# Layer-1 feed-forward: how the hidden-activation sums for the down projection are queued and when the queue starts

A Trainium2 kernel in Tile, reviewed for correctness before it was run.

## The reference

~~~python
import math
import jax, jax.numpy as jnp
from jax import lax
import numpy as np
D_MODEL = 1024
BATCH = 1
SEQ = 512
DEPTH = 2
N_MIXERS = 2
N_POOL_LAYERS = (DEPTH + 1) // 2
N_ATTN_LAYERS = DEPTH // 2
ALPHA = (2.0 * DEPTH) ** 0.25
BETA = (8.0 * DEPTH) ** -0.25
LN_EPS = 1e-5
POOL_WINDOWS = (2, 4, 8, 16)
N_GROUPS = len(POOL_WINDOWS)
GROUP_W = D_MODEL // N_GROUPS
HEAD_DIM = 64
N_HEADS = D_MODEL // (2 * HEAD_DIM)
V_DIM = 2 * HEAD_DIM
D_ATTN = N_HEADS * V_DIM
Q_BLOCK = 128
NUM_BUCKETS = 32
MAX_EXACT = NUM_BUCKETS // 2
MAX_DISTANCE = 128
D_FF = ((int(math.ceil(8 * D_MODEL / 3)) + 255) // 256) * 256
kernel_name = "hybrid_pool_diffattn_deepnorm"
def _layernorm(x, g, b):
    xf = x.astype(jnp.float32)
    mu = jnp.mean(xf, axis=-1, keepdims=True)
    var = jnp.mean(jnp.square(xf - mu), axis=-1, keepdims=True)
    y = (xf - mu) * lax.rsqrt(var + LN_EPS)
    return (y * g.astype(jnp.float32) + b.astype(jnp.float32)).astype(x.dtype)
def _multiscale_pool(x, w, scale):
    B, S, D = x.shape
    xg = x.astype(jnp.float32).reshape(B, S, N_GROUPS, GROUP_W)
    cs = jnp.pad(jnp.cumsum(xg, axis=1), ((0, 0), (1, 0), (0, 0), (0, 0)))
    t = jnp.arange(S)
    pooled = []
    for g, win in enumerate(POOL_WINDOWS):
        hi = cs[:, 1:, g]
        lo = jnp.pad(cs[:, :S + 1 - win, g], ((0, 0), (win - 1, 0), (0, 0)))
        cnt = jnp.minimum(t + 1, win).astype(jnp.float32)[None, :, None]
        pooled.append((hi - lo) / cnt)
    pooled = jnp.stack(pooled, axis=2)
    mixed = jnp.einsum('bsgc,gcd->bsgd', pooled - xg, w.astype(jnp.float32))
    return (mixed.reshape(B, S, D) * scale.astype(jnp.float32)).astype(x.dtype)
def _rel_bucket(rel):
    n = jnp.maximum(rel, 0)
    is_small = n < MAX_EXACT
    nf = jnp.maximum(n, 1).astype(jnp.float32)
    large = MAX_EXACT + (jnp.log(nf / MAX_EXACT) / math.log(MAX_DISTANCE / MAX_EXACT)
                         * (NUM_BUCKETS - MAX_EXACT)).astype(jnp.int32)
    large = jnp.minimum(large, NUM_BUCKETS - 1)
    return jnp.where(is_small, n, large)
def _diff_attention(x, w_qkv, w_o, lam_p, subln_g, rel_table, lambda_init):
    B, S, D = x.shape
    qkv = x @ w_qkv
    q, k, v = jnp.split(qkv, 3, axis=-1)
    q = q.reshape(B, S, N_HEADS, 2, HEAD_DIM).transpose(0, 2, 3, 1, 4)
    k = k.reshape(B, S, N_HEADS, 2, HEAD_DIM).transpose(0, 2, 3, 1, 4)
    v = v.reshape(B, S, N_HEADS, V_DIM).transpose(0, 2, 1, 3)
    lp = lam_p.astype(jnp.float32)
    lam = (jnp.exp(jnp.sum(lp[0] * lp[1])) - jnp.exp(jnp.sum(lp[2] * lp[3])) + lambda_init)
    sm_scale = HEAD_DIM ** -0.5
    outs = []
    for qb in range(S // Q_BLOCK):
        q0 = qb * Q_BLOCK
        kend = q0 + Q_BLOCK
        s = jnp.einsum('bhcqd,bhckd->bhcqk', q[:, :, :, q0:kend], k[:, :, :, :kend]).astype(jnp.float32) * sm_scale
        rel = (q0 + jnp.arange(Q_BLOCK))[:, None] - jnp.arange(kend)[None, :]
        bias = rel_table[_rel_bucket(rel)].astype(jnp.float32).transpose(2, 0, 1)
        s = jnp.where(rel >= 0, s + bias[None, :, None], -jnp.inf)
        p = jax.nn.softmax(s, axis=-1)
        a = p[:, :, 0] - lam * p[:, :, 1]
        outs.append(jnp.einsum('bhqk,bhkv->bhqv', a.astype(v.dtype), v[:, :, :kend]))
    o = jnp.concatenate(outs, axis=2).astype(jnp.float32)
    o = o * lax.rsqrt(jnp.mean(jnp.square(o), axis=-1, keepdims=True) + LN_EPS)
    o = o * subln_g.astype(jnp.float32) * (1.0 - lambda_init)
    o = o.transpose(0, 2, 1, 3).reshape(B, S, D_ATTN).astype(x.dtype)
    return o @ w_o
def _swiglu(x, w_gate, w_up, w_down):
    return (jax.nn.silu(x @ w_gate) * (x @ w_up)) @ w_down
def setup_inputs(seed: int = 0) -> dict:
    key = jax.random.key(seed)
    ks = jax.random.split(key, 20)
    f32 = jnp.float32
    nrm = lambda k, s: jax.random.normal(k, s, f32)
    x = nrm(ks[0], (BATCH, SEQ, D_MODEL))
    pool_w = nrm(ks[1], (N_POOL_LAYERS, N_GROUPS, GROUP_W, GROUP_W)) * (GROUP_W ** -0.5) * BETA
    pool_scale = 1.0 + 0.02 * nrm(ks[2], (N_POOL_LAYERS, D_MODEL))
    w_qk = nrm(ks[3], (N_ATTN_LAYERS, D_MODEL, 2 * D_ATTN)) * (D_MODEL ** -0.5)
    w_v = nrm(ks[4], (N_ATTN_LAYERS, D_MODEL, D_ATTN)) * (D_MODEL ** -0.5) * BETA
    w_qkv = jnp.concatenate([w_qk, w_v], axis=-1)
    w_o = nrm(ks[5], (N_ATTN_LAYERS, D_ATTN, D_MODEL)) * (D_ATTN ** -0.5) * BETA
    lam_p = 0.1 * nrm(ks[6], (N_ATTN_LAYERS, 4, HEAD_DIM))
    subln_g = 1.0 + 0.02 * nrm(ks[7], (N_ATTN_LAYERS, V_DIM))
    rel_table = 0.5 * nrm(ks[8], (NUM_BUCKETS, N_HEADS))
    w_gate = nrm(ks[9], (DEPTH, D_MODEL, D_FF)) * (D_MODEL ** -0.5) * BETA
    w_up = nrm(ks[10], (DEPTH, D_MODEL, D_FF)) * (D_MODEL ** -0.5) * BETA
    w_down = nrm(ks[11], (DEPTH, D_FF, D_MODEL)) * (D_FF ** -0.5) * BETA
    ln_mix_g = 1.0 + 0.02 * nrm(ks[12], (DEPTH, D_MODEL))
    ln_mix_b = 0.02 * nrm(ks[13], (DEPTH, D_MODEL))
    ln_ffn_g = 1.0 + 0.02 * nrm(ks[14], (DEPTH, D_MODEL))
    ln_ffn_b = 0.02 * nrm(ks[15], (DEPTH, D_MODEL))
    return {"x": x, "pool_w": pool_w, "pool_scale": pool_scale, "w_qkv": w_qkv, "w_o": w_o,
            "lam_p": lam_p, "subln_g": subln_g, "rel_table": rel_table, "w_gate": w_gate,
            "w_up": w_up, "w_down": w_down, "ln_mix_g": ln_mix_g, "ln_mix_b": ln_mix_b,
            "ln_ffn_g": ln_ffn_g, "ln_ffn_b": ln_ffn_b}
def reference(x, pool_w, pool_scale, w_qkv, w_o, lam_p, subln_g, rel_table, w_gate,
              w_up, w_down, ln_mix_g, ln_mix_b, ln_ffn_g, ln_ffn_b):
    for i in range(DEPTH):
        j = i // N_MIXERS
        if i % N_MIXERS == 0:
            h = _multiscale_pool(x, pool_w[j], pool_scale[j])
        else:
            lambda_init = 0.8 - 0.6 * math.exp(-0.3 * i)
            h = _diff_attention(x, w_qkv[j], w_o[j], lam_p[j], subln_g[j], rel_table, lambda_init)
        x = _layernorm(ALPHA * x + h, ln_mix_g[i], ln_mix_b[i])
        x = _layernorm(ALPHA * x + _swiglu(x, w_gate[i], w_up[i], w_down[i]), ln_ffn_g[i], ln_ffn_b[i])
    return x
_drawn_inputs = setup_inputs
def setup_inputs(seed=0):
    import zlib
    import numpy as np
    out = dict(_drawn_inputs(seed))
    spreads = {}
    factors = {'pool_scale': 8.0, 'subln_g': 8.0}
    for name, (base, spread) in spreads.items():
        noise = np.random.default_rng([zlib.crc32(name.encode()), seed]).standard_normal(out[name].shape)
        drawn = base * np.exp(spread * noise) if base else spread * noise
        out[name] = __import__('jax').numpy.asarray(drawn.astype(out[name].dtype))
    for name, factor in factors.items():
        out[name] = (out[name] * factor).astype(out[name].dtype)
    return out
~~~

## The kernel before

This version passed the check below.

Parts that the change does not touch are left out, as marked.

~~~python
import math
from contextlib import ExitStack
import numpy as np
import concourse.bass as bass
import concourse.tile as tile
from concourse import mybir
from concourse._compat import with_exitstack
from concourse.masks import make_identity
F32 = mybir.dt.float32
F32R = mybir.dt.float32r
BF16 = mybir.dt.bfloat16
AF = mybir.ActivationFunctionType
ALU = mybir.AluOpType
P = 128
S = 512
D = 1024
FF = 2816
DEPTH = 2
KB = D // P
SB = S // P
FB = FF // P
HEADS = 8
HD = 64
WINDOWS = (2, 4, 8, 16)
GW = D // 4
ALPHA = (2.0 * DEPTH) ** 0.25
EPS = 1e-5
LAMBDA_INIT = 0.8 - 0.6 * math.exp(-0.3 * 1)
NUM_BUCKETS = 32
MAX_EXACT = 16
MAX_DISTANCE = 128
MASKED = -1.0e30
LINE = 640
OFF = [0, 128, 384, 768]
AOFF = [896, 256, 640, 0]
AW = 1408
NSC = 1280
WARM = 6
WBUFS = 6
RAWS = 5
HALF = FB // 2
EXTRA = 8
OUTER = ("P1", "Q5", "P6", "Q3", "P2", "P7", "Q4")
DOWN = ("P1", "Q5", "P6", "Q3", "P7", "P2", "Q4")
SPLIT = tuple(tuple(range(k, HALF)) for k in (2, 0))
SPARE = 9
AHEAD = 2
GATE = ("P1", "Q5", "P6", "Q3", "P7", "P2", "Q4")
FIRST = [(k, p) for p in ("P1", "P2") for k in range(3)]
FIRST += [(k, "Q4") for k in range(3)]
FIRST += [(k, p) for p in ("Q5", "P6", "P7", "Q3") for k in range(3)]
PAIRS = [(0, 2), (2, 2), (4, 2), (6, 2), (8, 2), (10, 1)]
@with_exitstack
def trunk(ctx, tc, x, wall, pscale, lam_p, subln, table, lng, lnb, first, onehot, out):
    nc = tc.nc
    keep = ctx.enter_context(tc.tile_pool(name="keep", bufs=1))
    ps = ctx.enter_context(tc.tile_pool(name="ps", bufs=8, space=bass.MemoryType.PSUM))
    dram = ctx.enter_context(tc.tile_pool(name="dram", bufs=1, space=bass.MemoryType.DRAM))
    def bank(name):
        return ps.tile([P, 512], F32, tag="bank", name=name)
    xt = keep.tile([P, 2, 2, KB, 256], F32R, name="xt")
    def region(name):
        return keep.tile([P, 8192], F32R, tag="region", name=name)
    pooled = region("pooled").rearrange("p (i k t) -> p i k t", i=2, k=KB)
    ph, pl = pooled[:, 0], pooled[:, 1]
    def weight_pair(name):
        return tuple(
            keep.tile([P, 1024], F32R, tag=f"w{q}", name=f"{name}{q}", bufs=WBUFS) for q in "hl"
        )
    first_pair = weight_pair("pw0")
    res = keep.tile([P, SB, D], F32, name="res")
# ... lines 72 to 80 left out
    def fetch(upto):
        while fetched[0] < min(upto, total):
            c = fetched[0]
            raw = keep.tile([P, 1024], F32, tag="raw", name=f"raw{c}", bufs=RAWS)
            if c in sources and len(sources[c].shape) == 2:
                raws[c] = raw
                nc.sync.dma_start(out=raw, in_=sources[c])
# ... lines 88 to 104 left out
    def cast(upto):
        for c in range(divided[0], min(upto, total)):
            if c not in parts:
                fetch(c + RAWS)
                raw = raws[c]
# ... lines 110 to 126 left out
    ident = keep.tile([P, P], F32, name="ident")
    mhalf = keep.tile([P, 1], F32, name="mhalf")
    eps_t = keep.tile([P, 1], F32, name="eps_t")
    gbT = keep.tile([P, 2, 2 * DEPTH, KB], F32, name="gbT")
# ... lines 131 to 139 left out
    def load_gb(n, queue=nc.sync):
        gb = keep.tile([P, 2, D], F32, tag="gb", name=f"gb{n}")
# ... lines 142 to 148 left out
    def stat(n, s, d):
        if (n, s) not in stats:
            stats[n, s] = keep.tile([P, 2, 6], F32, tag="st", name=f"st{n}_{s}", bufs=4)
        nc.vector.bn_stats(stats[n, s][:, d, :], res[:, s, d * 512 : (d + 1) * 512])
    scales = {}
    def spread_of(n, s):
        mv = keep.tile([P, 2], F32, tag="mv", name=f"mv{n}_{s}", bufs=2)
        nc.vector.bn_aggr(mv, stats.pop((n, s)))
        rs = keep.tile([P, 1], F32, tag="rs", name=f"rs{n}_{s}", bufs=2)
# ... lines 158 to 164 left out
    def norm(n, s, done=None):
        if (n, s) not in scales:
            spread_of(n, s)
        mv, rs = scales.pop((n, s))
        z = res[:, s, :]
        if not done:
            nc.vector.tensor_scalar(
                z, z, scalar1=mv[:, 0:1], scalar2=rs, op0=ALU.subtract, op1=ALU.mult
# ... lines 173 to 200 left out
    def save_quarters():
        t = keep.tile([P, 2, 4, 256], F32, tag="gb", name=f"saved{len(gbs)}")
        for i in range(2):
            saved[0, i] = t[:, i]
    def turned_half(n, s, i, pt, y=None):
        own = y is not None
        if (s // 2, i) in saved:
            y = saved[s // 2, i][:, :, s % 2 * P : s % 2 * P + P]
        elif not own:
            y = keep.tile([P, 4, P], F32, tag="y", name=f"y{n}_{s}_{i}", bufs=2)
# ... lines 211 to 230 left out
    lines = dram.tile([HEADS, LINE], F32, name="lines")
    tsums = [dram.tile([4, len(PAIRS), P, 1024], F32, name=f"tsum{i}") for i in range(DEPTH)]
    gsum = dram.tile([3, 4, P, 1024], F32, name="gsum")
# ... lines 234 to 236 left out
    def gate_piece(k, p):
        b = gate_blocks(k)
        made = {"Q5": 0, "P6": 1, "P7": 2, "Q4": 3}
        return gsum[k, made[p]] if p in made else b[{"P1": 0, "P2": 3, "Q3": 2}[p]]
    def add_in_dram(dst, src):
        for j in range(2):
# ... lines 243 to 258 left out
    def sums_ahead():
        chains = []
        for k in range(3):
            g11, g12, g22, g21 = gate_blocks(k)
            chains.append(sums_of(g11, g12, g21, g22, *(gsum[k, m] for m in (0, 2, 3, 1))))
        for i in range(AHEAD):
            c = wall.shape[0] - FB + 4 * i
            chains.append(sums_of(*(wall[c + j] for j in range(4)), *(tsums[1][m, i] for m in range(4))))
        for i in range(0, len(chains), 2):
            for _ in zip(*chains[i : i + 2]):
                yield
    ctx.enter_context(tc.manual_schedule())
    with tc.tile_pool(name="pool", bufs=1) as pp:
        nc.scalar.preload_act_table_set("silu_and_others")
        scrow = pp.tile([1, D], F32, name="scrow")
        nc.scalar.dma_start(out=scrow, in_=pscale)
        d0 = pp.tile([16, 4, 16], F32, name="d0")
# ... lines 276 to 283 left out
        still = pp.tile([P, P], F32, name="still")
        nc.vector.memset(still, 0.0)
        pick = pp.tile([P, P], F32R, name="pick")
# ... lines 287 to 289 left out
        after = pp.tile([P, 144], F32, name="after")
# ... lines 291 to 299 left out
        srows = pp.tile([P, D], F32R, name="srows")
        for c in range(2):
            nc.gpsimd.memset(srows[:, c * 512 : (c + 1) * 512].bitcast(F32), 0.0)
        band = pp.tile([P, 4, 2 * P], F32, name="band")
# ... lines 304 to 306 left out
        tb = pp.tile([33, HEADS], F32, name="tb")
        nc.gpsimd.memset(tb, MASKED)
        lrows = pp.tile([2 * 2 * DEPTH * KB, P], F32, name="lrows")
# ... lines 310 to 314 left out
        oh_ = pp.tile([33, LINE], F32, name="oh_")
        nc.sync.dma_start(out=oh_, in_=onehot)
        fetch(3)
        edge = pp.tile([P, 4, 144], F32, name="edge")
# ... lines 319 to 339 left out
        scale = pp.tile([P, 512], F32, name="scale")
# ... lines 341 to 353 left out
        def pool_weights(c, between=lambda: None):
# ... lines 355 to 360 left out
            for cc in cols:
                nc.vector.tensor_tensor(l[:, cc], raw[:, cc], h[:, cc].bitcast(F32), op=ALU.subtract)
            pw.append((h, l))
            divided[0] += 1
        mm = nc.tensor.matmul
        def shares(half, s, source, a, b, o, first=False):
            for k in range(KB):
                g = k // 2
                c = (k % 2) * 256 + o
                mm(
                    made[half, g][:, c : c + b - a],
                    res[:, s, k * P : (k + 1) * P],
                    source[:, g, a:b],
                    start=first and k % 2 == 0,
                    stop=False,
                    skip_group_check=True,
# ... lines 377 to 386 left out
        def mixed(s, *ds):
            if s not in mixes:
                mixes[s] = [bank(f"mix{s}_{d}") for d in range(2)]
            acc = mixes[s]
# ... lines 391 to 423 left out
        tbh = pp.tile([33, HEADS], F32R, name="tbh")
        tbl = pp.tile([33, HEADS], F32R, name="tbl")
        ohr = pp.tile([33, LINE], F32R, name="ohr")
# ... lines 427 to 462 left out
        second = pp.tile([P, 4, P], F32, name="second")
# ... lines 464 to 483 left out
        line = pp.tile([HEADS, LINE], F32, name="line")
        far = pp.tile([HEADS, 1], F32, name="far")
# ... lines 486 to 493 left out
    ROWS = [slice(k, k + n) for k, n in PAIRS]
    def ffn(layer, late):
# ... lines 496 to 498 left out
        split_pairs = SPLIT[layer]
        early_sums = layer > 0
        c1 = c0 + 2 * FB + SPARE * layer
        w1 = c1 - (EXTRA + SPARE) * layer
        tt = nc.vector.tensor_tensor
        with tc.tile_pool(name=f"ffn{layer}", bufs=1) as fp:
            hid = fp.tile([P, FB, S], F32, name=f"hid{layer}")
# ... lines 506 to 508 left out
            ssum = dram.tile([P, 2, 2, HALF, 256], F32, name=f"ssum{layer}")
# ... lines 510 to 517 left out
            def fetch_item(j):
                p, i = items[j]
                w = 512 * PAIRS[i][1]
                t = keep.tile([P, 1024], F32, tag="raw", name=f"r{layer}_{j}", bufs=RAWS)[:, :w]
                src = {"P1": 0, "P2": 2, "Q3": 3}
                if p in src:
                    nc.sync.dma_start(out=t, in_=block(i, src[p]))
# ... lines 525 to 539 left out
            def step(kind, j):
                if kind == "cast" and steps and steps[-1][0] == "low":
                    steps.insert(len(steps) - 1, (kind, j))
                else:
                    steps.append((kind, j))
            def straight(c):
                step("cast", len(chunks))
                step("low", len(chunks))
                chunks.append((c, ()))
            if early_sums:
                for j, w in enumerate(FIRST):
                    place[w] = j
                    straight(c0 + j)
            for k in range(3 if early_sums else 0, HALF):
                j0 = index[k] = len(chunks)
                c = c0 + 4 * k + (SPARE if early_sums else 0)
                if k in split_pairs:
                    for j, p in enumerate(GATE):
# ... lines 558 to 564 left out
                    ).split(", "):
                        steps.append((w[:-2], j0 + int(w[-1])))
                else:
                    for i in range(4):
# ... lines 569 to 575 left out
            finished = set(halves)
            while steps and steps[0][1] in finished:
                steps.pop(0)
            steps = [w for w in steps if w[1] not in finished]
            def advance(upto, strict=False):
                upto = min(upto, len(chunks))
                while not all(j in finished for j in range(upto)):
                    kind, j = steps.pop(1 if strict and steps[0][1] >= upto else 0)
                    c, pair = chunks[j]
                    refill()
# ... lines 586 to 613 left out
            def gated(f, pg, pu):
                sg = keep.tile([P, S], F32, tag="y", name=f"sg{layer}_{f}", bufs=2)
# ... lines 616 to 621 left out
            def sums_of_x():
                def high(m, t):
                    nc.scalar.copy(xs[:, m, 0], t)
                def low(m, t):
                    tt(xs[:, m, 1], t, xs[:, m, 0].bitcast(F32), op=ALU.subtract)
                if early_sums:
                    r0, r1, r2, r3 = (saved[a, i] for a in (1, 0) for i in range(2))
                    saved.clear()
                else:
                    r0, r1, r2, r3 = spare(4), spare(15), spare(6), spare(17)
                    for a, b, t in ((0, 0, r2), (0, 1, r3), (1, 0, r0), (1, 1, r1)):
                        tt(t, quarter(a, 0, b).bitcast(F32), quarter(a, 1, b).bitcast(F32), op=ALU.add)
                        if b:
                            yield
                if early_sums:
                    tt(r1, r0, r1, op=ALU.subtract)
                    yield
# ... lines 639 to 677 left out
            def load_terms(k):
# ... lines 679 to 681 left out
                else:
                    src = wall[w1 + 20 : w1 + 22].rearrange("j p (r t) -> p j r t", r=2)
                if k % 2 == 0 and k < HALF - 1:
                    t = rows_of[:, :, 9:11, :]
                else:
                    t = keep.tile([P, 2, 2, 512], F32, tag="gb", name=f"b{layer}_{k}")
# ... lines 688 to 691 left out
            def add_terms(k):
# ... lines 693 to 695 left out
                else:
                    src = wall[w1 + 20 : w1 + 22].rearrange("j p (r t) -> p j r t", r=2)
                if k % 2 == 0 and k < HALF - 1:
                    t = rows_of[:, :, 9:11, :]
                else:
                    t = keep.tile([P, 2, 2, 512], F32, tag="gb", name=f"b{layer}_{k}")
# ... lines 702 to 712 left out
                for m in (3, 2):
                    q(out=dst[m], in_=t[:, 1, 0])
                owed.append((dst[2], src[:, 1, 0]))
                yield
            owed = []
# ... lines 718 to 740 left out
            summed_rows = [0]
            behind = []
            def weight_sums():
                g = sum_terms(summed_rows[0])
                summed_rows[0] += 1
                next(g)
                behind.append(g)
            def sum_hidden(k):
                first, second = hid[:, k, :256], hid[:, k, 256:]
                a12, a22 = hid[:, k + HALF, :256], hid[:, k + HALF, 256:]
                u = fp.tile([P, 2, 256], F32, tag="u", name=f"u{layer}_{k}", bufs=1)
                v = fp.tile([P, 2, 2, 256], F32R, tag="v", name=f"v{layer}_{k}", bufs=2)
# ... lines 753 to 761 left out
                nc.scalar.dma_start(out=ssum[:, :, :, k, :], in_=v.bitcast(F32))
            owing = []
            def in_turn():
                while owing:
                    yield from owing.pop(0)
            def catch_up():
                for g in list(behind):
                    if next(g, g) is g:
                        behind.remove(g)
            def split_item(j):
                w = 512 * PAIRS[items[j][1]][1]
                if final and j >= 30 and j % 3 == 2:
                    free = xt[:, j // 3 % 2, j // 6 % 2].rearrange("p k t -> p (k t)")
                    h, l = (free[:, o : o + w] for o in (0, 1024))
# ... lines 776 to 779 left out
            def left(j):
# ... lines 781 to 783 left out
                t = xs[:, j // 2 % 4, :, o : o + m, :]
                if p in ("P7", "Q3"):
                    nc.gpsimd.dma_start(out=t.bitcast(F32), in_=ssum[:, 0 if p == "P7" else 1, :, r, :])
                else:
                    q = slice(r.start + HALF, r.stop + HALF)
                    src = {
                        "P1": hid[:, r, :256], "Q5": hid[:, r, 256:], "P6": hid[:, r, :256],
                        "P2": hid[:, q, :256], "Q4": hid[:, q, 256:],
                    }[p]
                    if p == "P6":
# ... lines 794 to 805 left out
            def plain(f):
# ... lines 807 to 815 left out
                if f % 2:
                    behind.append(sum_hidden(k))
            def strassen(k):
                first_pairs = early_sums and k < 3
                names = {"P1": "A", "P6": "A", "P7": "A", "Q4": "D" if first_pairs else "A", "Q5": "C", "Q3": "C", "P2": "B"}
                opening = ("P1", "Q5", "Q4") if first_pairs else ("P1", "Q5", "P2")
                closing = ("Q4", "Q3", "P2", "P7") if first_pairs else ("Q4", "Q3", "P2")
                banks, tiles = {}, {}
                lefts = {
                    "P1": [quarter(0, i, 0) for i in range(2)],
                    "P2": [quarter(0, i, 1) for i in range(2)],
                    "Q4": [quarter(1, i, 1) for i in range(2)],
                }
                for m, p in enumerate(("Q5", "P6", "P7", "Q3")):
                    lefts[p] = [xs[:, m, i] for i in range(2)]
                rows = hid[:, k : k + HALF + 1 : HALF, :]
                first, second = rows[:, :, :256], rows[:, :, 256:]
                def both(t):
                    return t.rearrange("p (f t) -> p f t", f=2)
                def tile_of(i):
                    if first_pairs and i == 0:
                        return hid[:, (6, 7, 17)[k], :]
                    return keep.tile([P, S], F32, tag="y", name=f"sg{layer}_{k}_{i}", bufs=2)
                def run(p):
                    j = place[k, p]
                    if names[p] not in banks:
                        banks[names[p]] = bank(f"{names[p]}{layer}_{k}")
                    acc = banks[names[p]]
                    h, l = halves[j]
                    xh, xl = lefts[p]
                    for f in range(2):
                        o = acc[:, f * 256 : (f + 1) * 256]
                        for kk in range(4):
                            c = slice((4 * f + kk) * P, (4 * f + kk + 1) * P)
                            for e, (w, x) in enumerate(((h, xh), (h, xl), (l, xh))):
                                nc.tensor.matmul(
                                    o, w[:, c], x[:, kk, :],
                                    start=p in opening and f + kk + e == 0,
                                    stop=p in closing and (f, kk, e) == (1, 3, 2),
                                    skip_group_check=True,
                                )
                    acc = both(acc)
                    if first_pairs and p == "P1":
                        banks["B"] = bank(f"B{layer}_{k}")
                        nc.scalar.copy(both(banks["B"]), acc)
                    if first_pairs and p in ("P1", "P2"):
                        return
                    g1 = None
                    if p == "P1":
                        tiles[0] = tile_of(0)
                        nc.scalar.copy(both(tiles[0]), acc)
                    elif p == "Q5":
                        nc.scalar.copy(second, acc)
                    elif p == "P6":
                        nc.scalar.copy(first, acc)
                    elif p == "Q3":
                        tt(first, acc, first, op=ALU.subtract)
                    elif p == "P7":
                        tt(second, second, acc, op=ALU.subtract)
                    elif p == "P2":
                        tt(both(tiles[0]), acc, both(tiles[0]), op=ALU.add)
                    elif not first_pairs:
                        g1 = tile_of(1)
                        nc.scalar.activation(both(g1), acc, AF.Silu)
                    elif first_pairs:
                        tiles[1] = hid[:, (18, 8, 19)[k], :]
                        nc.scalar.copy(both(tiles[1]), acc)
                    if first_pairs and p == "P7":
                        g1 = tile_of(1)
                        tt(both(g1), acc, both(tiles[1]), op=ALU.add)
                        nc.scalar.activation(g1, g1, AF.Silu)
                        tt(second, both(g1), second, op=ALU.mult)
                    if j >= early:
                        ahead(j + 6)
                        catch_up()
                        if early_sums and j > 9:
                            next(chain, None)
                    if not early_sums and k == split_pairs[0] and p == "P1":
                        weight_sums()
                    if p == "P2":
                        nc.scalar.activation(tiles[0], tiles[0], AF.Silu)
                    elif p == ("Q3" if first_pairs else "Q4"):
                        tt(first, both(tiles[0]), first, op=ALU.mult)
                        if not first_pairs:
                            tt(second, both(g1), second, op=ALU.mult)
                        if not early_sums and k < HALF - 1:
                            weight_sums()
                        if not first_pairs:
                            behind.append(sum_hidden(k))
                        else:
                            owing.append(sum_hidden(k))
                def silu():
                    tiles[0] = tile_of(0)
                    nc.scalar.activation(tiles[0], banks["B"], AF.Silu)
                return run, silu
            early = 6 if early_sums else 3
            sums = sums_of_x()
            if early_sums:
                for i in range(2):
                    saved[1, i] = spare(4 + 11 * i)
                chain = all_terms()
                runs = [strassen(k) for k in range(3)]
                for j, (k, p) in enumerate(FIRST):
                    runs[k][0](p)
                    if j < 2:
                        advance(5 + j, True)
                        late[0, j]()
                    if j == 1:
                        nc.scalar.preload_act_table_set("silu_and_others")
                    if 2 <= j < early:
                        advance(j + 5, True)
                    if j in (3,4,5,6,7,8,9):
                        next(sums)
                    if j in (4,5,6):
                        runs[(4,5,6).index(j)][1]()
                    if p == "Q3" and k == 0:
                        behind.append(in_turn())
            else:
                accs = [(bank(f"g{layer}_{f}"), bank(f"u{layer}_{f}")) for f in range(early)]
                load_terms(0)
                load_terms(1)
                for lo in (0, 256):
                    for f in range(early):
                        for i in range(2):
                            product(accs[f][i], 2 * f + i, lo, lo + 256)
                            if not lo and (f, i) in late:
                                late[f, i]()
                            if not lo and f + i:
                                advance(6, True)
                                next(sums, None)
                        if lo:
                            advance(2 * f + 6)
                            gated(order[f], *accs[f])
                            catch_up()
                            next(sums, None)
                            if f < 2:
                                weight_sums()
                            if f == 1:
                                behind.append(sum_hidden(0))
                plain(early)
            for k in range(3 if early_sums else 2, HALF):
                run, _ = strassen(k)
                for p in GATE:
                    run(p)
            load_gb(n - 1)
            while behind:
                catch_up()
            fetched[0] = divided[0] = c1 + FB
            def store(s, c):
                nc.sync.dma_start(out=out[s * P : (s + 1) * P, c], in_=res[:, s, c])
            def add_to(s, d, acc, scale=1.0, op=ALU.add):
                z = res[:, s, d * 512 : (d + 1) * 512]
                nc.vector.scalar_tensor_tensor(z, z, scale, acc, op0=ALU.mult, op1=op)
            def multiply(j, accs, which):
                p, i = items[j]
                wh, wl, h, l = made[j]
                first = p in ("P1", "Q5", "P2") and i == 0
                last = i == len(PAIRS) - 1
                m = PAIRS[i][1]
                for s in which:
                    for k in range(m):
                        r = slice(s * P, (s + 1) * P)
                        c = slice(k * 512, (k + 1) * 512)
                        for e, (x, y) in enumerate(((h, wh), (h, wl), (l, wh))):
                            nc.tensor.matmul(
                                accs[s], x[:, k, r], y[:, c],
                                start=first and k == 0 and e == 0,
                                stop=last and k == m - 1 and e == 2,
                                skip_group_check=True,
                            )
            def gained(s, d):
                c = slice(d * 512, (d + 1) * 512)
                tt(res[:, s, c], res[:, s, c], gbs[n - 1][:, 0, c], op=ALU.mult)
            def shifted(s, d):
                c = slice(d * 512, (d + 1) * 512)
                added = s < 2 or d == 1
                nc.vector.scalar_tensor_tensor(
                    res[:, s, c], gbs[n - 1][:, 1, c], ALPHA if added else 1.0, res[:, s, c],
                    op0=ALU.mult, op1=ALU.add,
                )
            gains = {
                ("P1", 1): [(0, 0)], ("P1", 3): [(1, 0)],
                ("Q5", 0): [(2, 1)], ("Q5", 1): [(3, 1)], ("P6", 3): [(0, 1)], ("P6", 4): [(1, 1)],
                ("P7", 3): [(2, 0)], ("P7", 4): [(3, 0)],
            }
            shifts = {
                ("Q3", 0): [(0, 1)], ("Q3", 1): [(1, 1)], ("Q3", 2): [(2, 1)], ("P7", 0): [(3, 1)],
                ("P7", 1): [(0, 0)], ("P7", 2): [(1, 0)], ("P7", 3): [(2, 0)], ("P7", 4): [(3, 0)],
            }
            tail = 5 if final else 3
            banks = {}
            done = store if final else None
            for p in DOWN:
                j0 = DOWN.index(p) * len(PAIRS)
                if p in ("P1", "Q5", "P2"):
                    banks[p] = [bank(f"{p}_{layer}_{s}") for s in range(2)]
                accs = banks[{"P1": "P1", "Q5": "Q5", "Q3": "Q5", "P2": "P2"}.get(p, "P1")]
                together = len(PAIRS) - (tail if p == "Q4" else 0)
                for i in range(together):
                    j = j0 + i
                    more = 1 if final and j >= 30 else 0
                    prepare(j + 5 + more, j + 4 + more)
                    if p == "Q4":
                        if i == together - 1:
                            prepare(len(items), len(items))
                            if final:
                                nc.scalar.preload_act_table_set("natural_log_exp_and_others")
                            if not final:
                                ready(c1 + FB + 2)
                        for s in range(2):
                            if final or i == s:
                                spread_of(n, s)
                            if final or i == s + 1:
                                norm(n, s, done)
                    multiply(j, accs, range(2))
                    for s, d in gains.get((p, i), ()):
                        gained(s, d)
                    for s, d in shifts.get((p, i), ()):
                        shifted(s, d)
                if final and p == "P7":
                    load_gb(n, nc.gpsimd)
                for s in range(2):
# ... lines 1038 to 1041 left out
                    elif p == "P6":
                        add_to(s, 1, accs[s], ALPHA, op=ALU.subtract)
                    elif p == "Q3":
                        add_to(s, 1, accs[s])
                        stat(n, s, 1)
                    elif p == "P7":
                        add_to(2 + s, 1, accs[s], op=ALU.subtract)
                        stat(n, 2 + s, 1)
                    elif p == "P2":
                        add_to(s, 0, accs[s])
                        stat(n, s, 0)
                    elif p == "Q4":
                        if s == 0 and not final:
                            turn(n, 0)
                        for i in range(len(PAIRS) - tail, len(PAIRS)):
# ... lines 1057 to 1059 left out
                        norm(n, 2 + s, done)
                        if not final:
                            turn(n, 1 + s)
                            ready(c1 + FB + 3 + s)
            base[0] = c1 + FB
    def attention(late):
        n = 2
        with tc.tile_pool(name="attn", bufs=1) as ap:
            lp = ap.tile([P, 4, HD], F32, tag="bias", name="lp", bufs=2)
# ... lines 1069 to 1072 left out
            gcol = ap.tile([P, 1], F32, name="gcol")
            nc.sync.dma_start(out=gcol, in_=subln.rearrange("o p -> p o"))
            ones = ap.tile([P, P], F32R, name="ones")
            nc.gpsimd.memset(ones.bitcast(F32), 1.0)
            nlam = ap.tile([P, 1], F32, name="nlam")
            ah = ap.tile([P, AW], F32R, name="ah")
            al = ap.tile([P, AW], F32R, name="al")
            for t in (ah, al):
                nc.gpsimd.memset(t[:, :P].bitcast(F32), 0.0)
            def scalars():
                lj = ap.tile([P, HD], F32, name="lj")
                le = ap.tile([P, 2], F32, name="le")
# ... lines 1085 to 1104 left out
            quads = {
                "P1": (0, 0), "Q3": (1, 1), "P2": (1, 0),
            }
            sums = {"Q5": 0, "P6": 1, "P7": 2, "Q4": 3}
            wsum = dram.tile([4, 3, P, 512], F32, name="wsum")
# ... lines 1110 to 1137 left out
            assert c == cw + HEADS + EXTRA
            shift.append((c, EXTRA))
            for k, p in FIRST:
                sources[c] = gate_piece(k, p)
                c += 1
            shift.append((c, SPARE))
            def take(count):
                c = where[0]
# ... lines 1146 to 1149 left out
            def start_values(h, j):
                c, i = h // 2, h % 2
                if c not in vw:
                    vw[c] = take(2)
                if j == 0:
# ... lines 1155 to 1166 left out
            def values(h):
                for j in range(2):
                    if j or h not in started:
                        start_values(h, j)
                vh = ap.tile([P, 2, 256], F32R, tag="vh", name=f"vh{h}", bufs=3)
                vl = ap.tile([P, 2, 256], F32R, tag="vl", name=f"vl{h}", bufs=3)
# ... lines 1173 to 1191 left out
            def load_bias(h):
                t = ap.tile([P, S], F32, tag="bias", name=f"bias{h}", bufs=2)
# ... lines 1194 to 1203 left out
            def start_scores(h):
                soft[h] = [ap.tile([P, NSC], F32, tag=f"p{c}", name=f"p{c}_{h}") for c in range(2)]
                mn = ap.tile([P, 4, 2], F32, tag="mn", name=f"mn{h}", bufs=2)
                sm = ap.tile([P, 4, 2], F32, tag="sm", name=f"sm{h}", bufs=2)
                w1 = ap.tile([P, 4], F32, tag="w1", name=f"w1_{h}", bufs=2)
# ... lines 1209 to 1260 left out
            def mix(h):
# ... lines 1262 to 1273 left out
                sq = ap.tile([P, S], F32, tag="sq", name=f"sq{h}")
                sh = ap.tile([P, S], F32R, tag="sqh", name=f"sqh{h}")
                sl = ap.tile([P, S], F32R, tag="sql", name=f"sql{h}")
# ... lines 1277 to 1279 left out
            def root(h):
# ... lines 1281 to 1284 left out
                rs = ap.tile([P, S], F32, tag="rso", name=f"rso{h}")
# ... lines 1286 to 1288 left out
            kept = ap.tile([P, 3, S], F32, name="kept")
# ... lines 1290 to 1302 left out
            def head_sums(j, rs):
                if not ysum:
                    ysum.append(keep.tile([P, 4, 2, 256], F32R, tag="gb", name="ysum"))
                tt = nc.vector.tensor_tensor
                t = keep.tile([P, 2, 256], F32, tag="y", name=f"hs{j}", bufs=2)
# ... lines 1308 to 1320 left out
            def left(p, j, s):
                r = slice(s % 2 * P, s % 2 * P + P)
                if p in ("P6", "Q3"):
                    i = 6 * (p == "Q3") + j
                    return tuple(late_sums[:, i + 3 * e, r] for e in range(2))
                if p == "Q5":
                    return tuple(ysum[0][:, j, e, r] for e in range(2))
                if p == "P7":
                    return tuple(slots[j][:, e, 256 + r.start : 256 + r.stop] for e in range(2))
                h = j + (3 if p in ("P2", "Q4") else 0)
                o = 256 if p == "Q4" else 0
                return tuple(t[:, o + r.start : o + r.stop] for t in outs[h])
            def gather(acc, a, b, start):
                (ah_, al_), (bh_, bl_) = a, b
                for e, (x, y) in enumerate(((ah_, bh_), (ah_, bl_), (al_, bh_))):
                    nc.tensor.matmul(
                        acc, x, y, start=start and e == 0, stop=False, skip_group_check=True
                    )
            def outer(p, s, acc):
                for j in range(3):
                    w = parts[places[p] + j // 2]
                    o = j % 2 * 512
                    gather(
                        acc, left(p, j, s), tuple(t[:, o : o + 512] for t in w),
                        p in ("P1", "Q5", "P2") and j == 0,
                    )
            def others(s, d, acc, start=False):
                for j in range(2):
                    w = parts[places["plain"] + j]
                    gather(
                        acc, tuple(t[:, s * P : (s + 1) * P] for t in outs[6 + j]),
                        tuple(t[:, d * 512 : (d + 1) * 512] for t in w), start and j == 0,
                    )
            load_gb(n - 1)
# ... lines 1355 to 1430 left out
            scaled(last - 1)
            outer("Q3", 0, c[0])
            ready(cw + 9)
            for s in range(2):
                added(s, 1, a[s], ALPHA, ALU.subtract)
            ready(cw + 10)
            mix(last)
            outer("Q3", 1, c[1])
            ready(cw + 12)
            root(last)
            scaled(last)
            b = [bank(f"woB{s}") for s in range(2)]
            for s in range(2):
                outer("P2", s, b[s])
            ready(cw + 14)
            def top(s, d):
# ... lines 1447 to 1520 left out
def layout(w):
# ... lines 1522 to 1525 left out
    pw = w["pool_w"][0].reshape(4, 2, P, GW)
    pieces.append(pw.reshape(2, 2, 2, P, GW).transpose(0, 3, 1, 2, 4).reshape(2, P, 1024))
    def ffn(layer):
        g = cols(w["w_gate"][layer], P)
        u = cols(w["w_up"][layer], P)
        for k in range(HALF):
            f = [k, k + HALF]
            if k in SPLIT[layer]:
                halves = [m[f][:, :, h : h + 4] for m, h in ((g, 0), (u, 0), (u, 4), (g, 4))]
                pieces.append(np.stack(halves).transpose(0, 2, 1, 3, 4).reshape(4, P, 1024))
            else:
                pieces.append(np.stack([g[f], u[f]], 1).reshape(4, P, 1024))
        d = w["w_down"][layer].reshape(2, HALF, P, 2, 512)
        for k, n in PAIRS:
            q = d[:, k : k + n].transpose(0, 3, 2, 1, 4)
            if n == 2:
                pieces.append(q.reshape(4, P, 1024))
            else:
                pieces.append(q.reshape(2, 2, P, 512).transpose(0, 2, 1, 3).reshape(2, P, 1024))
    ffn(0)
    qkv = w["w_qkv"][0]
# ... lines 1547 to 1550 left out
    for h in range(HEADS):
        if h % 2 == 0:
            pieces.append(v[h // 2])
        pieces.append(np.stack([q[h], k[h]]))
    pieces.append(w["w_o"][0].reshape(HEADS, P, D))
    ffn(1)
    return np.ascontiguousarray(np.concatenate(pieces, 0))
def kernel(**inputs):
# ... lines 1559 to 1581 left out
    args = [
        nc.dram_tensor(n, a.shape, mybir.dt.from_np(a.dtype), kind="ExternalInput").ap()
        for n, a in arrays.items()
    ]
    args.append(nc.dram_tensor("out", (S, D), F32, kind="ExternalOutput").ap())
# ... lines 1587 to 1591 left out
~~~

## The change

In the second feed-forward layer, every `sum_hidden(k)` now goes through one queue, `owing`, which `in_turn()` drains one step per `catch_up()`. Previously the first three pairs used the queue and later pairs stepped on their own. The queue starts after product P2 of pair 3, so the vector work of the sums is spread evenly over the remaining gate products and no two sums are open at once. Layer 0 still appends directly to `behind`.

~~~diff
--- before.py
+++ after.py
@@ -899,12 +899,9 @@
                         if not first_pairs:
                             tt(second, both(g1), second, op=ALU.mult)
                         if not early_sums and k < HALF - 1:
                             weight_sums()
-                        if not first_pairs:
-                            behind.append(sum_hidden(k))
-                        else:
-                            owing.append(sum_hidden(k))
+                        (owing if early_sums else behind).append(sum_hidden(k))
                 def silu():
                     tiles[0] = tile_of(0)
                     nc.scalar.activation(tiles[0], banks["B"], AF.Silu)
                 return run, silu
@@ -927,10 +924,8 @@
                     if j in (3,4,5,6,7,8,9):
                         next(sums)
                     if j in (4,5,6):
                         runs[(4,5,6).index(j)][1]()
-                    if p == "Q3" and k == 0:
-                        behind.append(in_turn())
             else:
                 accs = [(bank(f"g{layer}_{f}"), bank(f"u{layer}_{f}")) for f in range(early)]
                 load_terms(0)
                 load_terms(1)
@@ -956,8 +951,10 @@
             for k in range(3 if early_sums else 2, HALF):
                 run, _ = strassen(k)
                 for p in GATE:
                     run(p)
+                    if early_sums and (k, p) == (3, "P2"):
+                        behind.append(in_turn())
             load_gb(n - 1)
             while behind:
                 catch_up()
             fetched[0] = divided[0] = c1 + FB
~~~

## The check

The check is the build for the chip, then a run in the instruction-level simulator with its race detector on. The run must end, and the outputs must be finite and agree with the reference within bounds. The ways it can end:

A. it passes
B. a data race: two accesses to the same memory (SBUF, PSUM or DRAM) that nothing orders, a PSUM bank conflict among them
C. a semaphore race: a wait that different increments can meet, or an increment or clear that is not ordered with a wait and can change what the wait sees
D. deadlock or hang: instructions wait on each other for ever, whether the build finds the cycle, the simulator stops, or the run times out
E. NaN or inf turns up in an output or on the way
F. wrong values: finite, but they differ from the reference by more than the check allows
G. a read of memory that was never written or still holds another tile's data, or an access out of bounds
H. the build refuses the kernel: no space, an operand or instruction that the hardware rules do not allow, or a check of the builder such as low-precision accumulation
I. the chip stops the program with an error

## The review, before the run

**Who joins the queue.** `(owing if early_sums else behind).append(sum_hidden(k))` sits in the branch `elif p == ("Q3" if first_pairs else "Q4")`. In layer 0, `early_sums` is false and `first_pairs` is never true, so nothing changes there. In layer 1, pairs 0–2 join at Q3 as before, and pairs 3–10 now join at Q4.

**Does the queue start?** `GATE` contains P2 and the loop starts at k = 3, so `(k, p) == (3, "P2")` holds exactly once. At that point `owing` holds pairs 0, 1 and 2.

**Can the queue run dry? This deserves the least trust.** `in_turn` is `while owing: yield from owing.pop(0)`. If a sum ends while `owing` is empty, the generator ends and `catch_up` removes it. Nothing restarts it, and `while behind` at the end does not look at `owing`.

- Number the `catch_up` calls from (3, Q4) as t = 1. Pairs 4–10 give 49 more, so t = 50 is (10, Q4).
- `catch_up()` precedes the append inside `run`. Pair i ≥ 3 is therefore available from t = 7(i−3)+2.
- With n yields per sum, pair i is requested at t = n·i+1. The condition is n·i ≥ 7i−20 for every i up to 10.
- Pair 10 gives 10n ≥ 50, so n ≥ 5.
- With n = 5, pairs 7, 8, 9 and 10 are requested at 36, 41, 46 and 51. They are available at 30, 37, 44 and 51.
- **Pair 8 must be rechecked.** The condition is 8n ≥ 36, and 40 satisfies it: the request is at 5·8+1 = 41 against 37. Pair 10 is met exactly, by the first call of the closing drain.
- With n = 4 the queue dies before pair 7. With n = 3 it dies at t = 19, before pair 6.

The yields are in the omitted body of `sum_hidden`. Six operations with a yield between each give five. P2 of pair 3 is then the earliest start that works, which suggests the author counted.

The old code points the other way. It allowed about ten calls for three sums before pair 3 joined `behind`, and `u` has `bufs=1`. Under strict program order, non-overlap would need 3n+1 ≤ 10, so n ≤ 3. This doubt stays open.

**If it ran dry.** The last pairs' `ssum` rows would stay unwritten. `left` would load them for Q3 and P7 through `nc.gpsimd.dma_start(out=t.bitcast(F32), in_=ssum[...])`, and the simulator would supply NaN. Q5, which comes earlier, would use `hid[:, r, 256:]` apparently without its sum, but with finite values.

**Tiles `u` and `v`.** One queue means sum k+1 is started only after sum k has issued its store. A single `u` slot and two `v` slots then suffice, and the new order is safer than the old for slot deadlock.

**`hid` hazards.** Sum k touches rows k and k+11. By t = 1, pairs 0–2 have finished all seven products. Each later pair queues its sum after `tt(second, both(g1), second, op=ALU.mult)`. The scratch rows 6, 7, 8, 17, 18 and 19 belong to pairs 6, 7 and 8, whose products write them before those sums run. Delaying the sums adds no earlier reader.

**Readers of the sums.** `while behind: catch_up()` precedes the `prepare` and `multiply` calls in the down projection's `for p in DOWN` loop. A live queue is fully traced before any reader, and Tile orders the DRAM write on the ACT queue before the gpsimd read.

**PSUM, semaphores and dtypes.** No bank, matmul flag, shape or dtype changes. Tile generates every semaphore. Numerics are the same arithmetic issued later.

**Space.** No tile is added.

The exact fit of the start point at five yields slightly outweighs the contrary reading of the old code.

Chances: A 0.46, B 0.01, C 0.01, D 0.03, E 0.30, F 0.06, G 0.11, H 0.01, I 0.01.

Forecast: A

## The result

The version produced NaN or inf.

~~~text
NonfiniteError: ssum1_6579 has 131072 nan elements, 100%
~~~

## The repair

A later version passed the same check. Against the failing version:

~~~diff
--- before.py
+++ after.py
@@ -42,19 +42,19 @@
 EXTRA = 8
 OUTER = ("P1", "Q5", "P6", "Q3", "P2", "P7", "Q4")
 DOWN = ("P1", "Q5", "P6", "Q3", "P7", "P2", "Q4")
 SPLIT = tuple(tuple(range(k, HALF)) for k in (2, 0))
 SPARE = 9
 AHEAD = 2
 GATE = ("P1", "Q5", "P6", "Q3", "P7", "P2", "Q4")
 FIRST = [(k, p) for p in ("P1", "P2") for k in range(3)]
 FIRST += [(k, "Q4") for k in range(3)]
-FIRST += [(k, p) for p in ("Q5", "P6", "P7", "Q3") for k in range(3)]
+FIRST += [(k, p) for ks in ((0,), (1,), (2,)) for p in ("Q5", "P6", "P7", "Q3") for k in ks]
 PAIRS = [(0, 2), (2, 2), (4, 2), (6, 2), (8, 2), (10, 1)]
 @with_exitstack
 def trunk(ctx, tc, x, wall, pscale, lam_p, subln, table, lng, lnb, first, onehot, out):
     nc = tc.nc
     keep = ctx.enter_context(tc.tile_pool(name="keep", bufs=1))
     ps = ctx.enter_context(tc.tile_pool(name="ps", bufs=8, space=bass.MemoryType.PSUM))
     dram = ctx.enter_context(tc.tile_pool(name="dram", bufs=1, space=bass.MemoryType.DRAM))
     def bank(name):
         return ps.tile([P, 512], F32, tag="bank", name=name)
@@ -756,19 +756,21 @@
                 tt(u[:, 1, :], u[:, 1, :], second, op=ALU.add)
                 yield
                 nc.scalar.copy(v[:, :, 0, :], u)
                 yield
                 tt(v[:, :, 1, :], u, v[:, :, 0, :].bitcast(F32), op=ALU.subtract)
                 yield
                 nc.scalar.dma_start(out=ssum[:, :, :, k, :], in_=v.bitcast(F32))
             owing = []
             def in_turn():
-                while owing:
+                for _ in range(HALF):
+                    while not owing:
+                        yield
                     yield from owing.pop(0)
             def catch_up():
                 for g in list(behind):
                     if next(g, g) is g:
                         behind.remove(g)
             def split_item(j):
                 w = 512 * PAIRS[items[j][1]][1]
                 if final and j >= 30 and j % 3 == 2:
                     free = xt[:, j // 3 % 2, j // 6 % 2].rearrange("p k t -> p (k t)")
@@ -943,19 +945,19 @@
                             gated(order[f], *accs[f])
                             catch_up()
                             next(sums, None)
                             if f < 2:
                                 weight_sums()
                             if f == 1:
                                 behind.append(sum_hidden(0))
                 plain(early)
             for k in range(3 if early_sums else 2, HALF):
-                run, _ = strassen(k)
+                run, *_ = strassen(k)
                 for p in GATE:
                     run(p)
                     if early_sums and (k, p) == (3, "P2"):
                         behind.append(in_turn())
             load_gb(n - 1)
             while behind:
                 catch_up()
             fetched[0] = divided[0] = c1 + FB
             def store(s, c):
~~~

## Which parts matter

Each of these was run through the same check:

- only the part of the repair at lines 51 to 51 (from `FIRST += [(k, p) for p in ("Q5", "P6", "P7", "Q3") for k in range(3)]`) of the failing version: produced NaN or inf, as before
- only the part of the repair at lines 765 to 765 (from `while owing:`) of the failing version: passed the check
- only the part of the repair at lines 952 to 952 (from `run, _ = strassen(k)`) of the failing version: produced NaN or inf, as before

## Why

**The fault.** The drain loop is `while owing:` followed by `yield from owing.pop(0)`. It ends the first time it finds the queue empty. `catch_up` then drops it through `behind.remove(g)`, and nothing appends it again. Sums queued later stay in `owing` as generators that never start. The closing `while behind:` does not look at `owing`.

Before the change this was harmless. The drain served only pairs 0–2, and later pairs went straight to `behind`. The change sends pairs 3–10 through the same drain.

**Counting.** Call the `catch_up` at (3, Q4) t = 1; each later `run` makes one call.

- `catch_up()` comes before the append in the same `run`, so pair i (i ≥ 3), queued at its Q4, can be taken from t = 7(i−3)+2.
- With n yields per sum, pair i is asked for at t = n·i+1.

The printed repair shows `sum_hidden` from line 756 on, with three yields before its `dma_start`. Lines 753–755 remain unseen, so n is at least 3.

- n = 3: pair 5 is asked for at 16 and is available at 16. Pair 6 is asked for at 19 but not available until 23. The drain ends at 19, and rows 6–10 of `ssum` are never written.
- n = 4: pair 7 is asked for at 29 and available at 30. Rows 7–10 are never written.

**The message.** `ssum1_6579 has 131072 nan elements, 100%` has the size of one load for Q3 or P7 covering two rows: 128 × 2 × 2 × 256 = 131072. One store of `v` has the same size, so the size alone does not tell a load from a store; a load is the reading that fits rows never written. Rows never written read as NaN. With n = 3, rows 6 and 7 are both missing, so the first bad load, Q3 for pair (6, 2), is wholly NaN. With n = 4, that load would be half NaN. The 100% therefore favours n = 3, if loads run in the order of `PAIRS` and the check stops at the first bad one.

**The repair.** The part at line 765 passed alone. It runs `for _ in range(HALF)` with `while not owing: yield`, so an empty queue costs a step instead of ending the drain. HALF is 11, and layer 1 queues exactly eleven sums (pairs 0–10). All are queued before the closing loop, so that loop finishes and writes every row. This cures the fault; it does not silence the check. If fewer than eleven sums were queued, the closing loop would spin for ever (not run).

The `FIRST` reorder alone still gave NaN. Pairs 0–2 are queued before t = 1 under either order, so the counts do not move. `run, *_` alone also gave NaN; `strassen` returns two values, so it changes nothing here.

**Not settled.** Whether n is 3 or 4 is not printed outright, and the message does not name the failing load.

## On a chip

Yes, by the code: the missing `ssum` rows are never written, yet the Q3 and P7 loads read them, so those products would use whatever bytes lay in that DRAM. The result would most likely be wrong with no error raised; no chip run is shown.

## The review in hindsight

The review found the mechanism: the drain ends on an empty queue, `ssum` rows stay unwritten, and NaN reaches the Q3 and P7 loads. It even computed "With n = 3 it dies at t = 19, before pair 6". It then forecast A and left E at 0.30.

The wrong step is "Six operations with a yield between each give five. P2 of pair 3 is then the earliest start that works, which suggests the author counted." The number was picked because it made the code work. The lines holding the yields were left out, but two printed facts spoke against that guess.

- The marker leaves nine lines, 753 to 761, before the printed `nc.scalar.dma_start`. Five operations and five yields before it need ten lines, at one statement per line. Five yields with four operations would still have fitted.
- The old version passed with `u` at `bufs=1`, and the review's own bound from it, in program order, was n ≤ 3. It called this "the other way" and left it open, though a passing run is stronger evidence than a fitting guess.

The arrival rate was also visible. After a head start of three, the queue gains one sum per seven calls and loses one per n, so by the review's own condition this drain with no wait survives only if n is at least 5.

## What to carry to other kernels

When a generator drains a list with `while queue:`, an empty list ends it for good, so widening what feeds the list calls for a count of arrivals against departures at every step. Check that the final drain cannot end while the list still holds work; that the drainer has ended does not show it. Where a count hangs on hidden lines, take bounds from a version known to pass before choosing a value that makes the new code fit.
